# A change to a kernel

A Trainium2 kernel in raw Bass. Each change is traced through the code before it is run; then its result is given, and at the end why.

## The inputs

From the reference program:

~~~python
D_MODEL = 1024
BATCH = 1
SEQ = 1024
DEPTH = 1
DEC_BATCH = 8
DEC_SEQ = 1
PAST_LEN = 8192
PAGE_SIZE = 128
D_MIX = D_MODEL
CONV_CH = D_MIX // 2
GDN_HEADS = 4
GDN_HEAD_DIM = (D_MIX - CONV_CH) // GDN_HEADS
GDN_DIM = GDN_HEADS * GDN_HEAD_DIM
CONV_A_K = 3
CONV_QKV_K = 4
CHUNK = 64
N_META = 16
N_GROUPS = 4
EXPERTS_PER_GROUP = 8
N_EXPERTS = N_GROUPS * EXPERTS_PER_GROUP
TOP_K = 2
D_FF = 256
EPS = 1e-6
IN_SIZES = (CONV_CH, CONV_CH, CONV_CH, GDN_DIM, GDN_DIM, GDN_DIM, GDN_DIM, GDN_HEADS, GDN_HEADS)
N_IN = sum(IN_SIZES)
kernel_name = "hymba_conv_gdn_hmoe_step"
_drawn_inputs = setup_inputs
def setup_inputs(seed: int = 0) -> dict:
    key = jax.random.key(seed)
    ks = jax.random.split(key, 24)
    f32 = jnp.float32
    nrm = lambda k, shp, sc: jax.random.normal(k, shp, f32) * sc
    dt = jnp.exp(jax.random.uniform(ks[9], (DEPTH, GDN_HEADS), f32, math.log(1e-3), math.log(1e-1)))
    return {
        "x_prompt": nrm(ks[0], (BATCH, SEQ, D_MODEL), 1.0),
        "x_sample": nrm(ks[1], (DEC_BATCH, DEC_SEQ, D_MODEL), 1.0),
        "state_conv_a": nrm(ks[2], (DEPTH, DEC_BATCH, CONV_A_K - 1, CONV_CH), 1.0),
        "state_conv_qkv": nrm(ks[3], (DEPTH, DEC_BATCH, CONV_QKV_K - 1, 3 * GDN_DIM), 1.0),
        "state_ssm": nrm(ks[4], (DEPTH, DEC_BATCH, GDN_HEADS, GDN_HEAD_DIM, GDN_HEAD_DIM), 0.1),
        "meta_tokens": nrm(ks[5], (N_META, D_MODEL), 1.0),
        "norm_mix": 1.0 + nrm(ks[6], (DEPTH, D_MODEL), 0.02),
        "w_in": nrm(ks[7], (DEPTH, D_MODEL, N_IN), D_MODEL ** -0.5),
        "conv_a_w": nrm(ks[8], (DEPTH, CONV_A_K, CONV_CH), CONV_A_K ** -0.5),
        "conv_qkv_w": nrm(ks[10], (DEPTH, CONV_QKV_K, 3 * GDN_DIM), CONV_QKV_K ** -0.5),
        "a_log": jnp.log(jax.random.uniform(ks[11], (DEPTH, GDN_HEADS), f32, 1.0, 16.0)),
        "dt_bias": dt + jnp.log(-jnp.expm1(-dt)),
        "o_norm": 1.0 + nrm(ks[12], (DEPTH, GDN_HEAD_DIM), 0.02),
        "w_out": nrm(ks[13], (DEPTH, D_MIX, D_MODEL), D_MIX ** -0.5),
        "norm_ffn": 1.0 + nrm(ks[14], (DEPTH, D_MODEL), 0.02),
        "router_group_w": nrm(ks[15], (DEPTH, D_MODEL, N_GROUPS), D_MODEL ** -0.5),
        "router_group_b": nrm(ks[16], (DEPTH, N_GROUPS), 0.01),
        "router_expert_w": nrm(ks[17], (DEPTH, D_MODEL, N_EXPERTS), D_MODEL ** -0.5),
        "router_expert_b": nrm(ks[18], (DEPTH, N_EXPERTS), 0.01),
        "w_gate": nrm(ks[19], (DEPTH, N_EXPERTS, D_MODEL, D_FF), D_MODEL ** -0.5),
        "w_up": nrm(ks[20], (DEPTH, N_EXPERTS, D_MODEL, D_FF), D_MODEL ** -0.5),
        "w_down": nrm(ks[21], (DEPTH, N_EXPERTS, D_FF, D_MODEL), D_FF ** -0.5),
        "norm_final": 1.0 + nrm(ks[22], (D_MODEL,), 0.02),
    }
def setup_inputs(seed=0):
    import zlib
    import numpy as np
    out = dict(_drawn_inputs(seed))
    spreads = {}
    factors = {'o_norm': 3.777,
     'norm_ffn': 3.079,
     'router_group_b': 4.957,
     'router_expert_b': 4.272,
     'norm_final': 2.784}
    for name, (base, spread) in spreads.items():
        noise = np.random.default_rng([zlib.crc32(name.encode()), seed]).standard_normal(out[name].shape)
        drawn = base * np.exp(spread * noise) if base else spread * noise
        out[name] = __import__('jax').numpy.asarray(drawn.astype(out[name].dtype))
    for name, factor in factors.items():
        out[name] = (out[name] * factor).astype(out[name].dtype)
    return out
~~~

## The kernel

This version passes the check below. Parts that the changes do not touch are left out, as marked.

~~~python
import math
import concourse.bass as bass
from concourse import mybir
F32 = mybir.dt.float32
F32R = mybir.dt.float32r
I32 = mybir.dt.int32
U32 = mybir.dt.uint32
ALU = mybir.AluOpType
ACT = mybir.ActivationFunctionType
AX = mybir.AxisListType
P = 128
D = 1024
KD = D // P
SEQ, META, SAMPLES = 1024, 16, 8
PROMPT = SEQ + META
TOK = PROMPT + SAMPLES
ZC = 350
# ... lines 18 to 25 left out
KA, KQ = 3, 4
NBLK = 28
GRP, EPG, NE = 4, 8, 32
FF = 256
KF = FF // P
C = 128
# ... lines 32 to 36 left out
RLEN = 3 + PROMPT + SAMPLES * KQ
# ... lines 38 to 47 left out
        self.at = self.base
        self.count = 0
    def place(self, name, shape, dt=F32, at=None):
        size = 4
        for s in shape[1:]:
            size *= s
        where = self.at if at is None else at
        t = self.nc.alloc_sbuf_tensor_at(name, shape, dt, offset=where)
        assert where + size <= self.end, (name, where + size - self.end)
        self.next = (where + size + 31) // 32 * 32
        if at is None:
            self.at = self.next
        return t
# ... lines 61 to 64 left out
def later(i):
    return not isinstance(i, int) or i > 0
SPENT = (("x_in0", 48), ("x_in1", 48), ("x_in2", 48), ("norm_in", 16), ("ab_in", 16), ("w_landed0", 160),
# ... lines 68 to 83 left out
        self.sem, self.n, self.k = sem, n, k
    def at(self, done):
        return self.n * (done - 1) + self.k + 1
class Again:
    def __init__(self, sem, ended):
        self.sem, self.ended = sem, ended
    def at(self, value):
        return self.ended + value
# ... lines 92 to 104 left out
    def again_pair(self, name, n=2):
        return [self.again(f"{name}{k}") for k in range(n)]
    def rounds(self, name, n):
        return [Step(self(name), n, k) for k in range(n)]
    def pair(self, name, n=2):
        return [self(f"{name}{k}") for k in range(n)]
# ... lines 111 to 116 left out
    io = Shared()
    io.x, io.w_in, io.w_ab, io.conv_a, io.conv_q, io.hist_a, io.hist_q = x, w_in, w_ab, conv_a, conv_q, hist_a, hist_q
    io.ssm, io.a_log, io.dt_bias, io.o_norm, io.norm_mix, io.norm_ffn = ssm, a_log, dt_bias, o_norm, norm_mix, norm_ffn
    io.norm_ffn_t = norm_ffn_t
    io.norm_final, io.w_out, io.r_w, io.r_b, io.w_gate, io.w_up, io.w_down = (
        norm_final, w_out, r_w, r_b, w_gate, w_up, w_down)
    io.y, io.new_hist, io.new_ssm_prompt, io.new_ssm_sample = y, new_hist, new_ssm_prompt, new_ssm_sample
    b.psum = nc.alloc_psum_tensor("psum", [P, 8, 512], F32)
    b.h2_dram = nc.dram_tensor("h2_rows", (TOK, D), F32, kind="Internal").ap()
    b.ye = nc.dram_tensor("expert_rows", (2 * TOK, D), F32, kind="Internal").ap()
    b.ident = m.place("ident", [P, P])
    b.upto = m.place("upto", [P, P])
    b.before = m.place("before", [P, P])
# ... lines 130 to 153 left out
    m.at = (m.at + 63) // 64 * 64
    b.R1 = m.at
    front = front_parts(nc, m, s, b, io)
    layout(m, b)
    sample = sample_parts(nc, m, s, b, io)
# ... lines 159 to 162 left out
def bank4(ps, bank, m, n):
    return ps[0:m, bank, :].rearrange("p (h n) -> p h n", h=4)[:, :, 0:n]
# ... lines 165 to 168 left out
SB = 39
# ... lines 170 to 189 left out
    def step(ins):
        nonlocal n
        n += 1
        ins.then_inc(done, 1)
        pool.wait_ge(done, n)
    sel = nc.gpsimd.affine_select
    step(nc.gpsimd.memset(b.ident[:, :], 0.0))
    step(sel(out=b.ident[:, :], in_=b.ident[:, :], compare_op=ALU.not_equal, fill=1.0, base=0,
             pattern=[[-1, P]], channel_multiplier=1))
# ... lines 199 to 209 left out
    step(sel(out=b.upto[:, :], in_=b.upto[:, :], compare_op=ALU.is_ge, fill=0.0, base=0,
             pattern=[[1, P]], channel_multiplier=-1))
    step(sel(out=b.before[:, :], in_=b.before[:, :], compare_op=ALU.is_gt, fill=0.0, base=0,
             pattern=[[1, P]], channel_multiplier=-1))
    step(sel(out=b.negmask[:, :], in_=b.negmask[:, :], compare_op=ALU.is_ge, fill=NEG, base=0,
             pattern=[[1, P]], channel_multiplier=-1))
    step(sel(out=b.offmask[:, :, :], in_=b.offmask[:, :, :], compare_op=ALU.is_ge, fill=0.0, base=-SB,
             pattern=[[-SB, NS], [0, SB]], channel_multiplier=1))
    step(sel(out=b.valid[:, 8:9], in_=b.valid[:, 8:9], compare_op=ALU.is_gt, fill=0.0, base=LAST,
             pattern=[[0, 1]], channel_multiplier=-1))
    step(sel(out=b.real[:, :], in_=b.real[:, :], compare_op=ALU.is_gt, fill=0.0, base=LEN8,
             pattern=[[0, 1]], channel_multiplier=-1))
# ... lines 222 to 224 left out
def front_parts(nc, m, s, b, io):
    ps = b.psum
# ... lines 227 to 236 left out
    m.at = b.R1
# ... lines 238 to 242 left out
        at = m.at
# ... lines 244 to 246 left out
    raw = [m.place(f"raw{k}", [P, RLEN]) for k in two]
    b.acc_at = m.at
    acc = [m.place(f"acc{k}", [P, RLEN]) for k in range(3)]
    b.th_at = m.at
    th = [m.place(f"th{k}", [P, RLEN]) for k in two]
# ... lines 252 to 269 left out
    m.at = (m.at + 63) // 64 * 64
# ... lines 271 to 277 left out
    m.at = pool_a
# ... lines 279 to 291 left out
    m.at = max(m.at, end_a)
    m.at = (m.at + 63) // 64 * 64
    b.pool_b = pool_b = m.at
    ck, dt, at, er, nb = [], [], [], [], []
# ... lines 296 to 303 left out
    m.at = pool_i
# ... lines 305 to 309 left out
    m.at = pool_b
# ... lines 311 to 321 left out
    turned, hi_ok, lo_ok, wab_hi, wab_lo = s("turned"), s("hi_ok"), s("lo_ok"), s("wab_hi"), s("wab_lo")
    w_landed, wh_ok, wl_ok = s.pair("w_landed", 3), s("wh_ok"), s("wl_ok")
# ... lines 324 to 336 left out
    inv_ok, xt_ok, x_out = s("inv_ok"), s("xt_ok"), s("x_out")
# ... lines 338 to 362 left out
    b.wo, b.th = wo, th[1]
# ... lines 364 to 507 left out
        parts = make_constants(pool, nc, s, b)
# ... lines 509 to 533 left out
        def split(t):
            n = rows(t)
            for q in two:
                act.wait_ge(turned, 2 * t + q + 1)
                a_(hh[:, 4 * q:4 * q + 4, t * P:t * P + n], bank4(ps, turn_bank(t) + q, P, n),
                   ACT.Copy).then_inc(hi_ok, 1)
# ... lines 540 to 979 left out
    def tensor(pe):
        mm, tp = nc.tensor.matmul, nc.tensor.transpose
        def turn(t):
            n = rows(t)
            pe.wait_ge(normed, t + 1)
            if t >= 2:
                pe.wait_ge(lo_ok, 2 * (t - 2) + 2)
            for q in two:
                for j in range(4):
                    kk = 4 * q + j
                    ins = tp(ps[:, turn_bank(t) + q, j * P:j * P + n], hb[t % 2][0:n, kk * P:kk * P + P],
                             b.ident[0:n, 0:n])
                ins.then_inc(turned, 1)
# ... lines 993 to 1127 left out
        for k in range(4, len(UNITS)):
            unit(k)
            if k == 4:
                pe.wait_ge(ab_copied, 1)
                pe.wait_ge(scaled, 1)
                for t in range(10):
                    lo, n = (t * CH, length(t)) if t < NC else (PROMPT, SAMPLES)
# ... lines 1135 to 1171 left out
    b.C = b.B + 3 * small
    b.D = b.w_at + 4 * small - KD * small
    b.E = (b.acc_at + 4 * RLEN + 63) // 64 * 64 - 4 * small
    b.G = b.D + 2 * 24576
    b.J = b.inv_at + 2 * 4 * (KD - 1) * 256
    b.K = b.pool_a
    b.K1 = b.K + 4 * SAMPLES * H * P
    b.K2 = b.K1 + 3 * small
    b.L = b.pool_b
    assert b.C + 1664 <= b.D and b.D + KD * small <= b.E and b.E + 6 * small <= b.th_at and b.J + 1664 <= b.os_at
def sample_parts(nc, m, s, b, io):
    ps = b.psum
# ... lines 1184 to 1187 left out
    m.at = b.K2 + 2 * 768
# ... lines 1189 to 1198 left out
    pe1, pe2, pe3, pe4, scaled, mult = (s("s_vals"), s("s_products"), s("s_norms"), s("s_rows"), s("s_scaled"),
                                        s.pair("s_outer"))
# ... lines 1201 to 1209 left out
        def step(ins):
            n[0] += 1
            ins.then_inc(v, 1)
            dve.wait_ge(v, n[0])
# ... lines 1214 to 1220 left out
    def stored(eng):
        eng.wait_ge(s.again("s_state_out").sem, s.again("s_state_out").at(16))
    def spreads(dve):
        step = stepper(dve)
# ... lines 1225 to 1230 left out
        step = stepper(dve)
# ... lines 1232 to 1242 left out
        step = stepper(dve)
# ... lines 1244 to 1251 left out
        step = stepper(dve)
# ... lines 1253 to 1268 left out
    def scale(pool):
# ... lines 1270 to 1275 left out
    def norm(act):
        act.wait_ge(pe3, 1)
        nc.scalar.activation(rs[:, 0, :, :].rearrange("p b h -> p (b h)"), ps[:, 5, 0:SH], ACT.Ln,
                             scale=1.0 / P, bias=b.eps[:, :]).then_inc(a, 1)
        act.wait_ge(a, 1)
        nc.scalar.activation(rs[:, 1, :, :], rs[:, 0, :, :], ACT.Exp, scale=-0.5).then_inc(a, 1)
    def multiply_a(act):
        for k in range(HALF_S):
            act.wait_ge(pe4, k + 1)
            for h in range(H):
                ins = nc.scalar.activation(outer[:, k, h, :], ps[:, BANKS[k], h * P:h * P + P], ACT.Copy,
                                           scale=b.smp[:, H + h, k:k + 1])
# ... lines 1288 to 1327 left out
    f.load, f.store, f.stored, f.spreads, f.first = load, store, stored, spreads, first
    f.second, f.third = second, third
    f.y_ready, f.add, f.scale, f.norm, f.multiply_a, f.multiply_v = y_ready, add, scale, norm, multiply_a, multiply_v
# ... lines 1331 to 1337 left out
def route_parts(nc, m, s, b, io, sample):
    ps = b.psum
# ... lines 1340 to 1347 left out
    m.at = b.B
    xt = [m.place(f"xt{k}", [P, D]) for k in range(2)]
# ... lines 1350 to 1354 left out
    m.at = b.K1
# ... lines 1356 to 1358 left out
    m.at = b.J
# ... lines 1360 to 1362 left out
    m.at = (b.th_at + 63) // 64 * 64
# ... lines 1364 to 1374 left out
        r[name] = m.place("r_" + name, [P, k])
    one = m.place("r_one", [P, 8])
# ... lines 1377 to 1383 stand in the diff
    cmp_ = m.place("r_cmp", [P, 2 * T, NE])
    nov, incl, first, zero = (m.place("r_" + name, [P, NE]) for name in ("nov", "incl", "first", "zero"))
# ... lines 1386 to 1389 left out
    b.he_at = m.at
# ... lines 1391 to 1394 left out
    prod, turned, turned_c, logits, lg_ok, h2_out = (s("out_prod"), s("x1_turned"), s("x1_copied"), s("logits"),
                                                     s("lg_ok"), s.pair("h2_out"))
    y_hi_ok, y_lo_ok, w_hi_ok, w_lo_ok, rwf_ok = (s("y_hi_ok"), s("y_lo_ok"), s("wo_hi_ok"), s("wo_lo_ok"),
                                                  s("rwf_ok"))
    iota, vr, exped = s("r_iota"), s("r_vec"), s("r_exp")
# ... lines 1400 to 1407 stand in the diff
    def rows(t):
        return P if t < 8 else LAST
    def h2_stored(eng):
        eng.wait_ge(h2_out[0], 16 * 5)
        eng.wait_ge(h2_out[1], 16 * 4)
# ... lines 1413 to 1434 left out
    def sync(sp):
# ... lines 1436 to 1440 left out
        sp.dma_start(xt[1][:, :], io.x[P:2 * P, :]).then_inc(x_in[1], 16)
# ... lines 1442 to 1445 left out
        for t in range(1, T):
            n = rows(t)
            if t >= 2:
                sp.wait_ge(x1_ok, t - 1)
                sp.dma_start(xt[t % 2][0:n, :], io.x[t * P:t * P + n, :]).then_inc(x_in[t % 2], 16)
            if t == 3:
                load_pair(sp, 3)
            if t >= 1:
                k = rows(t - 1)
                sp.wait_ge(h2_ok, t)
# ... lines 1456 to 1473 stand in the diff
        kw = dict(allow_small_or_imprecise_dtypes=True)
        it(iw[:, :], pattern=[[-1, 8]], base=8, channel_multiplier=0, **kw)
        it(ib[:, :], pattern=[[1, OV]], base=1, channel_multiplier=0, **kw)
        it(ic[:, :], pattern=[[1, C]], base=0, channel_multiplier=0, **kw)
        it(thr[:, :], pattern=[[C, PARTS - 1]], base=C, channel_multiplier=0, **kw)
        for k in range(2):
            it(vals[:, 0, k, :], pattern=[[-P, T]], base=NOWHERE, channel_multiplier=-1, **kw)
            it(vals[:, 1, k, :], pattern=[[-P, T]], base=NOWHERE - k * TOK, channel_multiplier=-1, **kw)
# ... lines 1482 to 1493 stand in the diff
        def copy_turned(t):
            n = rows(t)
            for g in range(2):
                act.wait_ge(turned, 2 * t + g + 1)
                if t >= 1:
                    act.wait_ge(logits, t)
                a_(xtt[:, 4 * g:4 * g + 4, 0:n], bank4(ps, 4 + g, P, n), ACT.Copy).then_inc(turned_c, 1)
# ... lines 1501 to 1557 left out
        def step(ins):
            count[0] += 1
            ins.then_inc(vr, 1)
            dve.wait_ge(vr, count[0])
# ... lines 1562 to 1585 left out
        step = stepper(dve)
# ... lines 1587 to 1631 left out
        def place(t):
            dve.wait_ge(pos_ok, t + 1)
            tt(tmp2[:, :, :], o12[:, :, t, :], bc1(ps[:, 6, 0:NE], 2), ALU.mult).then_inc(rank_ok, 1)
            dve.wait_ge(rank_ok, t + 1)
            step(red(rank[:, :, t], tmp2[:, :, :], AX.X, ALU.add))
            if t >= 1:
                dve.wait_ge(tabled, t)
            tt(in_slot[:, :, :], bc(rank[:, :, t], C), bc1(ic[:, :], 2), ALU.is_equal).then_inc(slot_ok, 1)
# ... lines 1640 to 1682 left out
        count[0], vr = 0, s.again("r_vec_extra")
        def step(ins):
            count[0] += 1
            ins.then_inc(vr.sem, 1)
            dve.wait_ge(vr.sem, vr.at(count[0]))
# ... lines 1688 to 1719 left out
        def step(ins):
            count[0] += 1
            ins.then_inc(vr.sem, 1)
            dve.wait_ge(vr.sem, vr.at(count[0]))
# ... lines 1724 to 1728 left out
    def tensor(pe):
        mm = nc.tensor.matmul
        def turn(t):
            n = rows(t)
            pe.wait_ge(x1_ok, t + 1)
            if t >= 1:
                pe.wait_ge(turned_c, 2 * t)
                pe.wait_ge(lg_ok, t)
            for g in range(2):
                for k in range(4):
                    kk = 4 * g + k
                    ins = nc.tensor.transpose(ps[:, 4 + g, k * P:k * P + n], b.x1[0:n, t, kk * P:kk * P + P],
                                              b.ident[0:n, 0:n])
                ins.then_inc(turned, 1)
# ... lines 1743 to 1842 left out
def gather(pool, b, k, e, done=None):
    pool.indirect_dma_start(b.xg[k][:, :], None, b.h2_dram,
                            bass.IndirectOffsetOnAxis(ap=b.slot_rows[:, 0, e:e + 1].bitcast(U32), axis=0),
# ... lines 1846 to 1901 stand in the diff
        pool.wait_ge(q.outb_ok.sem, q.outb_ok.at(n + 1))
        pool.indirect_dma_start(b.ye, bass.IndirectOffsetOnAxis(ap=b.slot_rows[:, 1, e:e + 1].bitcast(U32), axis=0),
                                out[p][:, :], None, bounds_check=2 * TOK - 1, oob_is_err=False
                                ).then_inc(q.scattered.sem, 16)
    def turn(pe, q, k):
        for g in range(2):
            for j in range(4):
                kk = 4 * g + j
# ... lines 1910 to 1970 stand in the diff
        pe.wait_ge(he_lo_ok[x.p].sem, he_lo_ok[x.p].at(x.n))
# ... lines 1972 to 1978 stand in the diff
                                           start=(f == 0 and i == 0), stop=(f == KF - 1 and i == 2))
        ins.then_inc(x.q.down_ok.sem, 1)
    def weight(e):
        return b.slot_w[:, bass.ds(e, 1)]
    def weigh_a(act, q, p, n, e):
        act.wait_ge(q.down_ok.sem, q.down_ok.at(n + 1))
        if later(n):
            act.wait_ge(q.scattered.sem, q.scattered.at(16 * n))
        nc.scalar.activation(out[p][:, 0:512], ps[0:C, 4 + 2 * p, :], ACT.Copy, scale=weight(e)
                             ).then_inc(q.outa_ok.sem, 1)
    def weigh_b(dve, q, p, n, e):
        dve.wait_ge(q.down_ok.sem, q.down_ok.at(n + 1))
        if later(n):
            dve.wait_ge(q.scattered.sem, q.scattered.at(16 * n))
        nc.vector.tensor_scalar(out[p][:, 512:D], ps[0:C, 5 + 2 * p, :], weight(e), None, ALU.mult
# ... lines 1994 to 2022 stand in the diff
            body(0)
        with eng.Fori(1, OV // 2) as n:
            with eng.If_lt(eng.to_reg(2 * n), count):
                body(n)
        return count
    def all_scattered(eng, count):
        for p in range(2):
            eng.wait_ge(main[p].scattered.sem, main[p].scattered.at(16 * (NE // 2)))
        for n in range(OV // 2):
# ... lines 2032 to 2039 stand in the diff
        @block.sync
        def _(sp):
# ... lines 2042 to 2059 stand in the diff
            final.weights(sp)
            final.loads(sp)
            sp.wait_ge(b.state_out, 16)
            sp.wait_ge(b.hist_out, 16)
            sample.stored(sp)
        @block.gpsimd
# ... lines 2066 to 2085 stand in the diff
                if n + 1 < OV // 2:
# ... lines 2087 to 2093 stand in the diff
                    for p in range(2):
                        pool.wait_ge(more[p].scattered.sem, more[p].scattered.at(16 * (n + 1)))
        @block.scalar
# ... lines 2097 to 2111 stand in the diff
                        act.wait_ge(main[p].gu_ok.sem, main[p].gu_ok.at(NE // 2))
# ... lines 2113 to 2118 stand in the diff
                    weigh_a(act, more[p], p, n, NE + 2 * n + p)
            act.wait_ge(b.ove_ok.sem, b.ove_ok.at(1))
            act.wait_ge(b.extra_ok.sem, b.extra_ok.at(1))
            count = further(act, body)
# ... lines 2123 to 2125 left out
        def _(dve):
            front.vector(dve)
# ... lines 2128 to 2142 stand in the diff
                for p in range(2):
                    swiglu(dve, more[p], p, n)
                for p in range(2):
                    if not later(n):
                        dve.wait_ge(main[p].scattered.sem, main[p].scattered.at(16 * (NE // 2)))
                    weigh_b(dve, more[p], p, n, NE + 2 * n + p)
            further(dve, body)
# ... lines 2150 to 2180 stand in the diff
                    pe.wait_ge(more_gathered[p].sem, more_gathered[p].at(16 * (n + 1)))
                    if p == 1:
# ... lines 2183 to 2197 stand in the diff
def final_parts(nc, m, s, b, io):
    m.at = b.D
    y0 = [m.place(f"y0_{t}", [P, D]) for t in range(TILES)]
    y1 = [m.place(f"y1_{t}", [P, D]) for t in range(TILES)]
# ... lines 2202 to 2205 left out
    ps = b.psum
# ... lines 2207 to 2250 left out
    def scales(dve):
        dve.wait_ge(w_in.sem, w_in.at(16))
        def scale(t):
# ... lines 2254 to 2296 left out
def laid_out(inputs):
# ... lines 2298 to 2301 left out
    blocks = w_in[:, :NBLK * P].reshape(KD, P, NBLK, P)
# ... lines 2303 to 2356 left out
~~~

## The check

Each version is built for the chip and then run in the instruction-level simulator with its race detector on. The run must end, and the outputs must be finite and agree with the reference within bounds. A version can fail by a data race, a semaphore race, a deadlock, NaN or inf, wrong values, a read of memory that it has not written, or a refusal by the build. The simulator fills memory that was never written with NaN and refuses most reads of bytes that still belong to an earlier tile.

## Change 1, to the kernel above

~~~diff
--- before.py
+++ after.py
@@ -1377,7 +1377,7 @@
     mg, ms, m1, m2, d, sg, ed, den = (one[:, k:k + 1] for k in range(8))
     lx = m.place("r_lx", [P, GRP, EPG])
     assert m.at <= b.th_at + 4 * RLEN
-    b.xg = [m.place(f"xg{k}", [C, D], at=at) for k, at in enumerate((b.L + 24576, b.L + 28672, b.G, b.G + 4096))]
+    b.xg = [m.place(f"xg{k}", [C, D], at=at) for k, at in enumerate((b.L + 24576, b.L + 28672, b.G))]
     m.at = (b.th_at + 4 * RLEN + 63) // 64 * 64
     in_slot2 = m.place("r_in_slot2", [P, 2 * T, C])
     spread2 = m.place("r_spread2", [P, 2 * T, 3, OV])
@@ -1400,8 +1400,8 @@
     os_ok, cum_ok, pos_ok, rank_ok, slot_ok, tabled, total_ok = (
         s("r_os"), s("r_cum"), s("r_pos"), s("r_rank"), s("r_slot"), s("r_tabled"), s("r_total"))
     b.rows_ok, b.w_ok = s("r_rows_ok"), s("r_w_ok")
-    b.w_landed = s.pair("expert_w", 4)
-    b.gathered = s.pair("e_gathered", 4)
+    b.gu_landed, b.d_landed = s.pair("expert_gu", SLOTS), s.pair("expert_d", SLOTS)
+    b.gathered = s.pair("e_gathered", SLOTS)
     b.slots = expert_slots(m, b)
     b.yt_in = s.pair("yt_in", 3)
     count = [0]
@@ -1456,18 +1456,17 @@
                 sp.dma_start(b.h2_dram[(t - 1) * P:(t - 1) * P + k, :], h2[(t - 1) % 2][0:k, :]
                              ).then_inc(h2_out[(t - 1) % 2], 16)
         sp.wait_ge(prod, T)
-        load_expert(sp, b, io, 0, 0)
-        load_expert(sp, b, io, 1, 1, parts=(0, 1))
+        load_gate_up(sp, b, io, 0, 0)
+        load_down(sp, b, io, 0, 0)
+        load_gate_up(sp, b, io, 1, 1)
     def sync_more(sp):
         for k in range(2):
             sp.wait_ge(b.gathered[k], 16)
-        load_expert(sp, b, io, 1, 1, parts=(2,))
+        load_down(sp, b, io, 1, 1)
         sample.wait_added(sp)
-        load_expert(sp, b, io, 2, 2)
         sample.store(sp)
-        sample.stored(sp)
-        h2_stored(sp)
-        load_expert(sp, b, io, 3, 3)
+        load_gate_up(sp, b, io, 2, 2)
+        load_down(sp, b, io, 2, 2)
     def gpsimd(pool):
         pool.wait_ge(b.ya_out[0], 16 * 2)
         it = nc.gpsimd.iota
@@ -1482,12 +1481,12 @@
         nc.gpsimd.memset(cum[0][:, :], 0.0).then_inc(iota, 1)
         sample.scale(pool)
         pool.wait_ge(prod, T)
-        for k in range(4):
+        for k in range(SLOTS):
             nc.gpsimd.memset(b.xg[k][:, :], 0.0).then_inc(iota, 1)
-        pool.wait_ge(iota, 5)
+        pool.wait_ge(iota, SLOTS + 1)
         h2_stored(pool)
         pool.wait_ge(b.rows_ok, 1)
-        for k in range(4):
+        for k in range(SLOTS):
             gather(pool, b, k, k)
     def scalar(act):
         a_ = nc.scalar.activation
@@ -1846,56 +1845,74 @@
                             bounds_check=TOK - 1, oob_is_err=False).then_inc(b.gathered[k] if done is None else done, 16)
 def expert_slots(m, b):
     slots = []
-    for k, at in enumerate((b.D, b.D + 24576, b.L, b.K)):
-        slots.append((m.place(f"wg{k}", [P, KD, FF], at=at), m.place(f"wu{k}", [P, KD, FF], at=at + 8192),
-                      m.place(f"wd{k}", [P, KF, D], at=at + 16384)))
+    for k, at in enumerate((b.D, b.D + 24576, b.L)):
+        slots.append((m.place(f"wgu{k}", [P, 2, KD, FF], at=at), m.place(f"wgu_lo{k}", [P, 2, KD, FF], F32R, at=at),
+                      m.place(f"wd{k}", [P, KF, D], at=at + 16384),
+                      m.place(f"wd_lo{k}", [P, KF, D], F32R, at=at + 16384)))
     return slots
-def load_expert(eng, b, io, e, k, sem=None, parts=(0, 1, 2)):
-    wg, wu, wd = b.slots[k]
-    sem = b.w_landed[k] if sem is None else sem
+def load_gate_up(eng, b, io, e, k, sem=None):
+    wgu = b.slots[k][0]
+    sem = b.gu_landed[k] if sem is None else sem
     e1 = bass.ds(e, 1)
-    if 0 in parts:
-        eng.dma_start(wg[:, :, :], io.w_gate[e1].rearrange("a (p k) f -> (a p) k f", k=KD)).then_inc(sem, 16)
-    if 1 in parts:
-        eng.dma_start(wu[:, :, :], io.w_up[e1].rearrange("a (p k) f -> (a p) k f", k=KD)).then_inc(sem, 16)
-    if 2 in parts:
-        eng.dma_start(wd[:, :, :], io.w_down[e1].rearrange("a (f p) d -> (a p) f d", p=P)).then_inc(sem, 16)
+    eng.dma_start(wgu[:, 0, :, :], io.w_gate[e1].rearrange("a (p k) f -> (a p) k f", k=KD)).then_inc(sem, 16)
+    eng.dma_start(wgu[:, 1, :, :], io.w_up[e1].rearrange("a (p k) f -> (a p) k f", k=KD)).then_inc(sem, 16)
+def load_down(eng, b, io, e, k, sem=None):
+    wd = b.slots[k][2]
+    sem = b.d_landed[k] if sem is None else sem
+    eng.dma_start(wd[:, :, :], io.w_down[bass.ds(e, 1)].rearrange("a (f p) d -> (a p) f d", p=P)).then_inc(sem, 16)
+SLOTS = 3
+KH = 3
+KP = 2 * KH
+PLAIN = 2
 class StepSems:
     def __init__(self, q):
         self.turned, self.xt_ok, self.gu_ok, self.tanh_ok = q["turned"], q["xt_ok"], q["gu_ok"], q["tanh_ok"]
         self.ge_ok, self.he_ok, self.down_ok = q["ge_ok"], q["he_ok"], q["down_ok"]
+        self.he_turned, self.he_copied = q["he_turned"], q["he_copied"]
         self.outa_ok, self.outb_ok, self.scattered = q["outa_ok"], q["outb_ok"], q["scattered"]
 def expert_stage(nc, m, s, b, io, front, sample, route):
     ps = b.psum
     xg = b.xg
-    m.at = b.K + 24576
-    xt = [m.place(f"xgt{k}", [P, KD, C]) for k in range(2)]
+    m.at = b.K
+    w_hi = [[m.place(f"wgu_hi{p}{h}", [P, 2, KH, FF], F32R) for h in range(2)] for p in range(2)]
+    xt_f, xt_hi, xt_rest = [], [], []
+    for p in range(2):
+        at = m.at
+        xt_f.append(m.place(f"xgt{p}", [P, KD, C]))
+        xt_hi.append(m.place(f"xgt_hi{p}", [P, KP, C], F32R, at=at))
+        xt_rest.append(m.place(f"xgt_rest{p}", [P, KD - KP, C], at=at + 4 * KP * C))
     assert m.at <= b.L
     m.at = b.B
     out = [m.place(f"out{k}", [C, D]) for k in range(2)]
-    th = [m.place(f"thx{k}", [P, KF, C]) for k in range(2)]
-    ge = [m.place(f"ge{k}", [P, KF, C]) for k in range(2)]
+    th = [m.place(f"thx{k}", [C, FF]) for k in range(2)]
+    ge = [m.place(f"ge{k}", [C, FF]) for k in range(2)]
     assert m.at <= b.C
-    m.at = b.he_at
-    he = [m.place(f"he{k}", [P, KF, C]) for k in range(2)]
-    m.at = (b.G + 8192 + 63) // 64 * 64
+    m.at = b.G + 4096
+    xt_lo = [m.place(f"xgt_lo{k}", [P, KP, C], F32R) for k in range(2)]
     he_hi = [m.place(f"he_hi{k}", [P, KF, C], F32R) for k in range(2)]
     he_lo = [m.place(f"he_lo{k}", [P, KF, C], F32R) for k in range(2)]
-    m.at = (b.th_at + 4 * RLEN + 63) // 64 * 64
     wd_hi = [m.place(f"wd_hi{k}", [P, KF, D], F32R) for k in range(2)]
     assert m.at <= b.he_at
-    wd_lo = [m.place(f"wd_lo{k}", [P, KF, D], F32R, at=at + 16384)
-             for k, at in enumerate((b.D, b.D + 24576, b.L, b.K))]
-    names = "turned xt_ok gu_ok tanh_ok ge_ok he_ok down_ok outa_ok outb_ok scattered".split()
+    m.at = b.he_at
+    he = [m.place(f"he{k}", [C, FF]) for k in range(2)]
+    he_t = [m.place(f"he_t{k}", [P, KF, C]) for k in range(2)]
+    names = "turned xt_ok gu_ok tanh_ok ge_ok he_ok he_turned he_copied down_ok outa_ok outb_ok scattered".split()
     q = {n: s.again_pair("e_" + n) for n in names[:-1]}
     q["scattered"] = [Again(s(f"e_scattered{p}"), 0) for p in range(2)]
     gathered = b.gathered
     main = [StepSems({n: q[n][p] for n in names}) for p in range(2)]
-    qm = {n: s.again_pair("v_" + n) for n in names[:-1]}
+    blocks = NE // 2
+    final_count = dict(turned=blocks, xt_ok=2 * blocks, gu_ok=blocks, tanh_ok=blocks, ge_ok=blocks, he_ok=blocks,
+                       he_turned=blocks, he_copied=1, down_ok=blocks, outa_ok=blocks, outb_ok=blocks)
+    qm = {n: [Again(q[n][p].sem, q[n][p].ended + final_count[n]) for p in range(2)] for n in names[:-1]}
     qm["scattered"] = [Again(s(f"v_scattered{p}"), 0) for p in range(2)]
     more = [StepSems({n: qm[n][p] for n in names}) for p in range(2)]
     more_w, more_gathered = s.again_pair("v_w"), [Again(s(f"v_gathered{p}"), 0) for p in range(2)]
-    wd_hi_ok, wd_lo_ok, he_hi_ok, he_lo_ok = (s.again_pair("e_" + n) for n in ("wd_hi", "wd_lo", "he_hi", "he_lo"))
+    more_k = (NE % SLOTS, (NE + 1) % SLOTS)
+    wd_hi_ok, wd_lo_ok, he_hi_ok, he_lo_ok, xt_lo_ok = (
+        s.again_pair("e_" + n) for n in ("wd_hi", "wd_lo", "he_hi", "he_lo", "xt_lo"))
+    w_hi_ok = [s.again_pair(f"e_wgu_hi{h}") for h in range(2)]
+    w_lo_ok = [s.again_pair(f"e_wgu_lo{h}") for h in range(2)]
     b.ove_ok, b.extra_ok = s.again("r_ove_ok"), s.again("r_extra_ok")
     def scatter(pool, q, p, n, e):
         pool.wait_ge(q.outa_ok.sem, q.outa_ok.at(n + 1))
@@ -1910,61 +1927,108 @@
                 ins = nc.tensor.transpose(ps[:, 2 + g, j * P:j * P + C], xg[k][:, kk:kk + KD * (P - 1) + 1:KD],
                                           b.ident[0:C, 0:C])
         ins.then_inc(q.turned.sem, 1)
+    def rows_turned(lo, n):
+        return ps[:, 2:4, :].rearrange("p g n -> p (g n)")[:, lo * C:(lo + n) * C].rearrange("p (k c) -> p k c", c=C)
     def copy_turned(act, q, p, n):
         act.wait_ge(q.turned.sem, q.turned.at(n + 1))
         if later(n):
             act.wait_ge(q.gu_ok.sem, q.gu_ok.at(n))
         for g in range(2):
-            nc.scalar.activation(xt[p][:, 4 * g:4 * g + 4, :], bank4(ps, 2 + g, P, C), ACT.Copy
+            nc.scalar.activation(xt_f[p][:, 4 * g:4 * g + 4, :], rows_turned(4 * g, 4), ACT.Copy
                                  ).then_inc(q.xt_ok.sem, 1)
+    def turned_high(act, x):
+        act.wait_ge(x.q.turned.sem, x.q.turned.at(x.n + 1))
+        act.wait_ge(x.q.gu_ok.sem, x.q.gu_ok.at(x.n))
+        nc.scalar.activation(xt_hi[x.p][:, :, :], rows_turned(0, KP), ACT.Copy).then_inc(x.q.xt_ok.sem, 1)
+        nc.scalar.activation(xt_rest[x.p][:, :, :], rows_turned(KP, KD - KP), ACT.Copy).then_inc(x.q.xt_ok.sem, 1)
+    def turned_low(dve, x):
+        dve.wait_ge(x.q.xt_ok.sem, x.q.xt_ok.at(2 * x.n + 1))
+        nc.vector.tensor_tensor(xt_lo[x.p][:, :, :], rows_turned(0, KP), xt_hi[x.p][:, :, :].bitcast(F32), ALU.subtract
+                                ).then_inc(xt_lo_ok[x.p].sem, 1)
+    def half_of(w, h):
+        return w[:, :, KH * h:KH * h + KH, :]
+    def gate_up_high(act, x, h):
+        if h == 0:
+            act.wait_ge(b.gu_landed[x.k], 32 * (x.r + 1))
+            act.wait_ge(x.q.gu_ok.sem, x.q.gu_ok.at(x.n))
+        nc.scalar.activation(w_hi[x.p][h][:, :, :, :], half_of(b.slots[x.k][0], h), ACT.Copy
+                             ).then_inc(w_hi_ok[h][x.p].sem, 1)
+    def gate_up_low(dve, x, h):
+        dve.wait_ge(w_hi_ok[h][x.p].sem, w_hi_ok[h][x.p].at(x.n))
+        nc.vector.tensor_tensor(half_of(b.slots[x.k][1], h), half_of(b.slots[x.k][0], h),
+                                w_hi[x.p][h][:, :, :, :].bitcast(F32), ALU.subtract).then_inc(w_lo_ok[h][x.p].sem, 1)
+    def gate_up_bank(p):
+        return ps[0:C, p, :].rearrange("c (g f) -> c g f", g=2)
     def gate_up(pe, q, p, n, k):
         pe.wait_ge(q.xt_ok.sem, q.xt_ok.at(2 * n + 2))
-        for g in range(2):
-            for f in range(KF):
-                o = (g * KF + f) * P
-                for kk in range(KD):
-                    ins = nc.tensor.matmul(ps[:, p, o:o + C], b.slots[k][g][:, kk, f * P:f * P + P],
-                                           xt[p][:, kk, :], start=(kk == 0), stop=(kk == KD - 1))
+        for kk in range(KD):
+            ins = nc.tensor.matmul(gate_up_bank(p), xt_f[p][:, kk, :], b.slots[k][0][:, :, kk, :],
+                                   start=(kk == 0), stop=(kk == KD - 1))
         ins.then_inc(q.gu_ok.sem, 1)
+    def gate_up_in_parts(pe, x):
+        pe.wait_ge(x.q.xt_ok.sem, x.q.xt_ok.at(2 * x.n + 2))
+        pe.wait_ge(xt_lo_ok[x.p].sem, xt_lo_ok[x.p].at(x.n))
+        raw, low = b.slots[x.k][0], b.slots[x.k][1]
+        hi_x, lo_x = xt_hi[x.p], xt_lo[x.p]
+        for h in range(2):
+            pe.wait_ge(w_lo_ok[h][x.p].sem, w_lo_ok[h][x.p].at(x.n))
+            for j in range(KH):
+                kk = KH * h + j
+                hi_w, lo_w = w_hi[x.p][h][:, :, j, :], low[:, :, kk, :]
+                for i, (a, w) in enumerate(((hi_x, hi_w), (hi_x, lo_w), (lo_x, hi_w))):
+                    ins = nc.tensor.matmul(gate_up_bank(x.p), a[:, kk, :], w, start=(kk == 0 and i == 0),
+                                           stop=(kk == KP - 1 and i == 2))
+            if h == 0:
+                for kk in range(KP, KD):
+                    nc.tensor.matmul(gate_up_bank(x.p), xt_rest[x.p][:, kk - KP, :], raw[:, :, kk, :],
+                                     start=False, stop=False)
+        ins.then_inc(x.q.gu_ok.sem, 1)
     def tanh(act, q, p, n):
         act.wait_ge(q.gu_ok.sem, q.gu_ok.at(n + 1))
-        nc.scalar.activation(th[p][:, :, :], bank4(ps, p, P, C)[:, 0:KF], ACT.Tanh, scale=0.5).then_inc(q.tanh_ok.sem, 1)
+        nc.scalar.activation(th[p][:, :], ps[0:C, p, 0:FF], ACT.Tanh, scale=0.5).then_inc(q.tanh_ok.sem, 1)
     def swiglu(dve, q, p, n):
         dve.wait_ge(q.tanh_ok.sem, q.tanh_ok.at(n + 1))
-        g = bank4(ps, p, P, C)
-        nc.vector.scalar_tensor_tensor(ge[p][:, :, :], th[p][:, :, :], 1.0, g[:, 0:KF], ALU.add, ALU.mult
+        nc.vector.scalar_tensor_tensor(ge[p][:, :], th[p][:, :], 1.0, ps[0:C, p, 0:FF], ALU.add, ALU.mult
                                        ).then_inc(q.ge_ok.sem, 1)
         dve.wait_ge(q.ge_ok.sem, q.ge_ok.at(n + 1))
-        nc.vector.scalar_tensor_tensor(he[p][:, :, :], ge[p][:, :, :], 0.5, g[:, KF:2 * KF], ALU.mult, ALU.mult
+        nc.vector.scalar_tensor_tensor(he[p][:, :], ge[p][:, :], 0.5, ps[0:C, p, FF:2 * FF], ALU.mult, ALU.mult
                                        ).then_inc(q.he_ok.sem, 1)
+    def gated_turned(p):
+        return ps[:, p, 0:KF * C].rearrange("p (f c) -> p f c", f=KF)
+    def turn_gated(pe, q, p, n):
+        pe.wait_ge(q.he_ok.sem, q.he_ok.at(n + 1))
+        for f in range(KF):
+            ins = nc.tensor.transpose(ps[:, p, f * C:f * C + C], he[p][:, f * P:f * P + P], b.ident[0:C, 0:C])
+        ins.then_inc(q.he_turned.sem, 1)
+    def copy_gated(act, q, p, n):
+        act.wait_ge(q.he_turned.sem, q.he_turned.at(n + 1))
+        nc.scalar.activation(he_t[p][:, :, :], gated_turned(p), ACT.Copy).then_inc(q.he_copied.sem, 1)
     def down(pe, q, p, n, k):
-        pe.wait_ge(q.he_ok.sem, q.he_ok.at(n + 1))
+        pe.wait_ge(q.he_copied.sem, q.he_copied.at(n + 1))
         if later(n):
             pe.wait_ge(q.outa_ok.sem, q.outa_ok.at(n))
             pe.wait_ge(q.outb_ok.sem, q.outb_ok.at(n))
         for c in range(2):
             for f in range(KF):
-                ins = nc.tensor.matmul(ps[0:C, 4 + 2 * p + c, :], he[p][:, f, :],
+                ins = nc.tensor.matmul(ps[0:C, 4 + 2 * p + c, :], he_t[p][:, f, :],
                                        b.slots[k][2][:, f, c * 512:c * 512 + 512], start=(f == 0), stop=(f == KF - 1))
         ins.then_inc(q.down_ok.sem, 1)
-    def in_parts(x):
-        return not isinstance(x.e, int) or x.e >= 2
     def down_weight_high(act, x):
-        act.wait_ge(b.w_landed[x.k], 48 * (x.r + 1))
+        act.wait_ge(b.d_landed[x.k], 16 * (x.r + 1))
         act.wait_ge(x.q.down_ok.sem, x.q.down_ok.at(x.n))
-        if isinstance(x.e, int) and x.e < 4:
+        if x.j < 4:
             act.wait_ge(b.extra_ok.sem, b.extra_ok.at(1))
         nc.scalar.activation(wd_hi[x.p][:, :, :], b.slots[x.k][2][:, :, :], ACT.Copy).then_inc(wd_hi_ok[x.p].sem, 1)
     def down_weight_low(dve, x):
         dve.wait_ge(wd_hi_ok[x.p].sem, wd_hi_ok[x.p].at(x.n))
-        nc.vector.tensor_tensor(wd_lo[x.k][:, :, :], b.slots[x.k][2][:, :, :], wd_hi[x.p][:, :, :].bitcast(F32),
+        nc.vector.tensor_tensor(b.slots[x.k][3][:, :, :], b.slots[x.k][2][:, :, :], wd_hi[x.p][:, :, :].bitcast(F32),
                                 ALU.subtract).then_inc(wd_lo_ok[x.p].sem, 1)
-    def he_high(act, x):
-        act.wait_ge(x.q.he_ok.sem, x.q.he_ok.at(x.n + 1))
-        nc.scalar.activation(he_hi[x.p][:, :, :], he[x.p][:, :, :], ACT.Copy).then_inc(he_hi_ok[x.p].sem, 1)
-    def he_low(dve, x):
+    def gated_high(act, x):
+        act.wait_ge(x.q.he_turned.sem, x.q.he_turned.at(x.n + 1))
+        nc.scalar.activation(he_hi[x.p][:, :, :], gated_turned(x.p), ACT.Copy).then_inc(he_hi_ok[x.p].sem, 1)
+    def gated_low(dve, x):
         dve.wait_ge(he_hi_ok[x.p].sem, he_hi_ok[x.p].at(x.n))
-        nc.vector.tensor_tensor(he_lo[x.p][:, :, :], he[x.p][:, :, :], he_hi[x.p][:, :, :].bitcast(F32),
+        nc.vector.tensor_tensor(he_lo[x.p][:, :, :], gated_turned(x.p), he_hi[x.p][:, :, :].bitcast(F32),
                                 ALU.subtract).then_inc(he_lo_ok[x.p].sem, 1)
     def down_in_parts(pe, x):
         pe.wait_ge(wd_lo_ok[x.p].sem, wd_lo_ok[x.p].at(x.n))
@@ -1972,7 +2036,7 @@
         pe.wait_ge(x.q.outa_ok.sem, x.q.outa_ok.at(x.n))
         pe.wait_ge(x.q.outb_ok.sem, x.q.outb_ok.at(x.n))
         for f in range(KF):
-            parts = ((he_hi, wd_hi[x.p]), (he_hi, wd_lo[x.k]), (he_lo, wd_hi[x.p]))
+            parts = ((he_hi, wd_hi[x.p]), (he_hi, b.slots[x.k][3]), (he_lo, wd_hi[x.p]))
             for i, (h, w) in enumerate(parts):
                 for c in range(2):
                     ins = nc.tensor.matmul(ps[0:C, 4 + 2 * x.p + c, :], h[x.p][:, f, :], w[:, f, c * 512:c * 512 + 512],
@@ -1994,29 +2058,27 @@
                                 ).then_inc(q.outb_ok.sem, 1)
     def block_of(j, i=0):
         x = Shared()
-        x.e, x.p, x.n, x.k, x.r, x.q = 4 * i + j, j % 2, 2 * i + j // 2, j % 4, i + j // 4, main[j % 2]
-        x.last, x.last_n = main[1 - j % 2], 2 * i + (j + 1) // 2
+        x.j, x.e, x.p, x.n, x.k, x.r, x.q = j, 6 * i + j, j % 2, 3 * i + j // 2, j % 3, 2 * i + j // 3, main[j % 2]
+        x.last, x.last_n, x.parts = main[1 - j % 2], 3 * i + (j + 1) // 2, j >= PLAIN
         return x
-    def staggered(eng, front, mid, back):
+    def staggered(front, half, mid, back, loop):
+        def step(j, i=0):
+            if j + 2 < NE:
+                front(block_of(j + 2, i))
+            half(block_of(j, i))
+            if j + 1 < NE:
+                mid(block_of(j + 1, i), block_of(j + 2, i) if j + 2 < NE else None)
+            back(block_of(j, i), block_of(j + 2, i) if j + 2 < NE else None)
         front(block_of(0))
-        mid(block_of(0))
+        mid(block_of(0), None)
         front(block_of(1))
-        for j in range(4):
-            front(block_of(j + 2))
-            mid(block_of(j + 1))
-            back(block_of(j))
-        with eng.Fori(1, 7) as i:
-            for j in range(4):
-                front(block_of(j + 2, i))
-                mid(block_of(j + 1, i))
-                back(block_of(j, i))
-        for e in (30, 31):
-            front(block_of(e))
-            mid(block_of(e - 1))
-            back(block_of(e - 2))
-        mid(block_of(31))
-        back(block_of(30))
-        back(block_of(31))
+        for j in range(2):
+            step(j)
+        with loop(0, 4) as i:
+            for j in range(2, 8):
+                step(j, i)
+        for j in range(26, NE):
+            step(j)
     def further(eng, body):
         count = eng.to_reg(eng.value_load(b.ove[0:1, OV:OV + 1], min_val=0, max_val=OV))
         with eng.If_lt(eng.to_reg(0), count):
@@ -2032,8 +2094,6 @@
             with eng.If_lt(eng.to_reg(2 * n), count):
                 for p in range(2):
                     eng.wait_ge(more[p].scattered.sem, more[p].scattered.at(16 * (n + 1)))
-    def nothing(x):
-        pass
     final = final_parts(nc, m, s, b, io)
     stages = front
     with nc.Block() as block:
@@ -2042,18 +2102,36 @@
             front.sync(sp)
             route.sync(sp)
             route.sync_more(sp)
-            with sp.Fori(0, 7) as i:
-                for k in range(4):
-                    sp.wait_ge(main[k % 2].down_ok.sem, main[k % 2].down_ok.at(2 * i + k // 2 + 1))
-                    load_expert(sp, b, io, 4 * i + 4 + k, k)
+            def next_gate_up(j, i=0):
+                x = block_of(j, i)
+                sp.wait_ge(x.q.gu_ok.sem, x.q.gu_ok.at(x.n + 1))
+                load_gate_up(sp, b, io, x.e + SLOTS, x.k)
+            def next_down(j, i=0):
+                x = block_of(j, i)
+                sp.wait_ge(x.q.down_ok.sem, x.q.down_ok.at(x.n + 1))
+                load_down(sp, b, io, x.e + SLOTS, x.k)
+            next_gate_up(0)
+            for j in range(2):
+                next_gate_up(j + 1)
+                next_down(j)
+            with sp.Fori(0, 4) as i:
+                for j in range(2, 8):
+                    next_gate_up(j + 1, i)
+                    next_down(j, i)
+            for j in range(26, NE - SLOTS):
+                if j + 1 < NE - SLOTS:
+                    next_gate_up(j + 1)
+                next_down(j)
             def body(n):
                 for p in range(2):
                     if later(n):
                         sp.wait_ge(more[p].down_ok.sem, more[p].down_ok.at(n))
                     else:
-                        sp.wait_ge(main[p].down_ok.sem, main[p].down_ok.at(NE // 2 - 1))
+                        x = block_of(NE + p - SLOTS)
+                        sp.wait_ge(x.q.down_ok.sem, x.q.down_ok.at(x.n + 1))
                     e = sp.value_load(b.ove[0:1, bass.ds(2 * n + p, 1)], min_val=0, max_val=NE - 1)
-                    load_expert(sp, b, io, e, p, more_w[p].sem)
+                    load_gate_up(sp, b, io, e, more_k[p], more_w[p].sem)
+                    load_down(sp, b, io, e, more_k[p], more_w[p].sem)
             sp.wait_ge(b.ove_ok.sem, b.ove_ok.at(1))
             count = further(sp, body)
             all_scattered(sp, count)
@@ -2066,20 +2144,22 @@
         def _(pool):
             front.gpsimd(pool)
             route.gpsimd(pool)
-            for e in range(NE):
-                x = block_of(e)
-                if e == NE - 4:
+            for e in range(NE + 1):
+                if e == NE - SLOTS:
                     pool.wait_ge(b.ove_ok.sem, b.ove_ok.at(1))
                     pool.wait_ge(b.extra_ok.sem, b.extra_ok.at(1))
                     count = pool.to_reg(pool.value_load(b.ove[0:1, OV:OV + 1], min_val=0, max_val=OV))
-                if e < NE - 2:
+                if e < NE - 1:
+                    x = block_of(e)
                     pool.wait_ge(x.q.turned.sem, x.q.turned.at(x.n + 1))
-                if e + 4 < NE:
-                    gather(pool, b, x.k, e + 4)
-                elif e < NE - 2:
-                    with pool.If_lt(pool.to_reg(0), count):
-                        gather(pool, b, x.k, e + 4, more_gathered[x.k].sem)
-                scatter(pool, x.q, x.p, x.n, e)
+                    if e + SLOTS < NE:
+                        gather(pool, b, x.k, e + SLOTS)
+                    else:
+                        with pool.If_lt(pool.to_reg(0), count):
+                            gather(pool, b, x.k, e + SLOTS, more_gathered[e + SLOTS - NE].sem)
+                if e >= 1:
+                    x = block_of(e - 1)
+                    scatter(pool, x.q, x.p, x.n, e - 1)
             for p in range(2):
                 pool.wait_ge(main[p].scattered.sem, main[p].scattered.at(16 * (NE // 2)))
             for n in range(OV // 2):
@@ -2087,7 +2167,7 @@
                     with pool.If_lt(pool.to_reg(2 * n + 2), count):
                         for p in range(2):
                             pool.wait_ge(more[p].turned.sem, more[p].turned.at(n + 1))
-                            gather(pool, b, p, NE + 2 * n + 2 + p, more_gathered[p].sem)
+                            gather(pool, b, more_k[p], NE + 2 * n + 2 + p, more_gathered[p].sem)
                 with pool.If_lt(pool.to_reg(2 * n), count):
                     for p in range(2):
                         scatter(pool, more[p], p, n, NE + 2 * n + p)
@@ -2097,15 +2177,32 @@
         def _(act):
             front.scalar(act)
             route.scalar(act)
-            def back(x):
+            def front_(x):
+                if x.parts:
+                    turned_high(act, x)
+                else:
+                    copy_turned(act, x.q, x.p, x.n)
+            def half(x):
+                if x.parts:
+                    gated_high(act, x)
+                else:
+                    copy_gated(act, x.q, x.p, x.n)
+            def mid(x, y):
+                if x.j == 1:
+                    tanh(act, x.q, x.p, x.n)
+                    sample.stored(act)
+                    gate_up_high(act, y, 0)
+                else:
+                    if y is not None:
+                        gate_up_high(act, y, 0)
+                    if x.parts:
+                        down_weight_high(act, x)
+                    tanh(act, x.q, x.p, x.n)
+                if y is not None:
+                    gate_up_high(act, y, 1)
+            def back(x, y):
                 weigh_a(act, x.q, x.p, x.n, x.e)
-            def mid(x):
-                if in_parts(x):
-                    down_weight_high(act, x)
-                tanh(act, x.q, x.p, x.n)
-                if in_parts(x):
-                    he_high(act, x)
-            staggered(act, lambda x: copy_turned(act, x.q, x.p, x.n), mid, back)
+            staggered(front_, half, mid, back, act.Fori)
             def body(n):
                 for p in range(2):
                     if not later(n):
@@ -2113,6 +2210,8 @@
                     copy_turned(act, more[p], p, n)
                 for p in range(2):
                     tanh(act, more[p], p, n)
+                for p in range(2):
+                    copy_gated(act, more[p], p, n)
                 for p in range(2):
                     if not later(n):
                         act.wait_ge(main[p].scattered.sem, main[p].scattered.at(16 * (NE // 2)))
@@ -2128,15 +2227,26 @@
             route.vector(dve)
             sample.add(dve)
             route.vector_extra(dve)
-            def mid(x):
-                if in_parts(x):
+            def front_(x):
+                if x.parts:
+                    turned_low(dve, x)
+            def half(x):
+                if x.parts:
+                    gated_low(dve, x)
+            def mid(x, y):
+                if y is not None and x.j != 1:
+                    gate_up_low(dve, y, 0)
+                if x.parts:
                     down_weight_low(dve, x)
                 swiglu(dve, x.q, x.p, x.n)
-                if in_parts(x):
-                    he_low(dve, x)
-                if isinstance(x.e, int) and x.e == 1:
+                if x.j == 1:
                     route.vector_tables(dve)
-            staggered(dve, nothing, mid, lambda x: weigh_b(dve, x.q, x.p, x.n, x.e))
+                    gate_up_low(dve, y, 0)
+            def back(x, y):
+                weigh_b(dve, x.q, x.p, x.n, x.e)
+                if y is not None:
+                    gate_up_low(dve, y, 1)
+            staggered(front_, half, mid, back, dve.Fori)
             dve.wait_ge(b.ove_ok.sem, b.ove_ok.at(1))
             dve.wait_ge(b.extra_ok.sem, b.extra_ok.at(1))
             def body(n):
@@ -2150,31 +2260,39 @@
             final.scales(dve)
         @block.tensor
         def _(pe):
-            def front(x):
+            def front_(x):
                 if later(x.last_n):
                     pe.wait_ge(x.last.xt_ok.sem, x.last.xt_ok.at(2 * x.last_n))
+                if x.j > PLAIN:
+                    pe.wait_ge(xt_lo_ok[1 - x.p].sem, xt_lo_ok[1 - x.p].at(x.last_n - 1))
                 pe.wait_ge(gathered[x.k], 16 * (x.r + 1))
                 turn(pe, x.q, x.k)
-                if isinstance(x.e, int) and x.e == 0:
+                if x.j == 0:
                     route.idle_products(pe, 4)
                     route.totals(pe)
-            def mid(x):
-                if not later(x.e):
+            def half(x):
+                turn_gated(pe, x.q, x.p, x.n)
+            def mid(x, y):
+                if x.j == 0:
                     sample.multiplied(pe)
-                pe.wait_ge(b.w_landed[x.k], 48 * (x.r + 1))
-                gate_up(pe, x.q, x.p, x.n, x.k)
-                if isinstance(x.e, int) and x.e == 1:
+                pe.wait_ge(b.gu_landed[x.k], 32 * (x.r + 1))
+                if x.parts:
+                    gate_up_in_parts(pe, x)
+                else:
+                    gate_up(pe, x.q, x.p, x.n, x.k)
+                if x.j == 1:
                     route.tensor_extra(pe)
-            def back(x):
-                if isinstance(x.e, int) and x.e == 1:
+            def back(x, y):
+                if x.j == 1:
                     pe.wait_ge(b.extra_ok.sem, b.extra_ok.at(1))
-                if in_parts(x):
+                if x.parts:
                     down_in_parts(pe, x)
                 else:
+                    pe.wait_ge(b.d_landed[x.k], 16 * (x.r + 1))
                     down(pe, x.q, x.p, x.n, x.k)
             stages.tensor(pe)
             route.tensor(pe)
-            staggered(pe, front, mid, back)
+            staggered(front_, half, mid, back, pe.Fori)
             pe.wait_ge(b.ove_ok.sem, b.ove_ok.at(1))
             def body(n):
                 for p in range(2):
@@ -2183,15 +2301,17 @@
                         pe.wait_ge(more[0].xt_ok.sem, more[0].xt_ok.at(2 * n + 2))
                     elif later(n):
                         pe.wait_ge(more[1].xt_ok.sem, more[1].xt_ok.at(2 * n))
-                    turn(pe, more[p], p)
+                    turn(pe, more[p], more_k[p])
                 for p in range(2):
                     pe.wait_ge(more_w[p].sem, more_w[p].at(48 * (n + 1)))
-                    gate_up(pe, more[p], p, n, p)
+                    gate_up(pe, more[p], p, n, more_k[p])
+                for p in range(2):
+                    turn_gated(pe, more[p], p, n)
                 for p in range(2):
                     if not later(n):
                         pe.wait_ge(main[p].outa_ok.sem, main[p].outa_ok.at(NE // 2))
                         pe.wait_ge(main[p].outb_ok.sem, main[p].outb_ok.at(NE // 2))
-                    down(pe, more[p], p, n, p)
+                    down(pe, more[p], p, n, more_k[p])
             further(pe, body)
             final.sums(pe)
 SUMMED = (0, 2, 4, 6)
~~~

### Trace

1. The diff in order.
- `b.xg` drops to three tiles: L+24576, L+28672, G.
- `b.w_landed` (4) becomes `gu_landed` and `d_landed` (3 each); `gathered` goes from 4 to 3.
- `sync` and `sync_more` load experts 0, 1, 2, with `sample.stored` and `h2_stored` gone from that place.
- `gpsimd` does three memsets and three gathers.
- Slots hold `wgu`/`wgu_lo` and `wd`/`wd_lo` on the same bytes.
- `expert_stage` puts `w_hi` and `xgt` at K, `xt_lo`, `he_hi`, `he_lo`, `wd_hi` from G+4096, and `he`, `he_t` at `he_at`.
- The `qm` semaphores become continuations of `q`.
- Gate/up output is token-major; the gated rows are turned on PE into bank p.
- `block_of` has period 6 and `staggered` is rewritten; the SP, Pool, ACT, DVE and PE bodies follow it, and the overflow bodies use `more_k`.

2. Space. `wgu` is 2·8·256·4 = 16384 bytes and `wd` 8192, so a slot is 24576 and slot 1 ends at G. At K: four `w_hi` of 2·3·256·4 = 6144 make 24576, plus two `xgt` of 4096, the same 32768 as before. `xgt_hi` takes 3072 bytes and `xgt_rest` the other 1024. From G+4096: 6144 + 2048 + 2048 + 16384 ends at G+30720, which `assert m.at <= b.he_at` guards. `he` plus `he_t` take 4096 bytes at `he_at`, 2048 more than before; lines 1391-1394 are left out and whether anything sits there is not shown.

3. Can `w_hi` at K overwrite sample or h2 data, since SP's two waits went? ACT runs `sample.stored(act)` in `mid` for `x.j == 1`, before the first `gate_up_high`. For h2, Pool runs `h2_stored(pool)` before the gathers, PE waits `gathered`, and ACT waits `turned` in its first front. Both old conditions therefore precede ACT's first write.

4. Does the G area clash with routing scratch? `xt_lo[0]` (G+4096..7168) lies in the old `xg[3]` bytes. `xt_lo[1]` reaches G+10240, formerly guarded by `extra_ok`. Its first write is block 3 in step 1, after `vector_tables` on DVE; its chain through ACT needs PE's `turn(3)`, after `tensor_extra` on PE. `wd_hi` and `he_hi` follow `down_weight_high(2)`, which waits `extra_ok` because `x.j < 4`. What remains is other scratch whose addresses are left out.

5. Indices. `block_of(2)`: k=2, r=0, n=1, p=0, last_n=1. Middle, i=1, j=5: e=11, k=2, r=3, n=5, p=1, last_n=6, and blocks 0,2,...,10 are six. i=3, j=9: e=27, k=0, r=9, n=13. The prologue covers 0-1, the loop 2-25, the tail 26-31. SP's gate/up calls run j=0..28 and load 3..31, as do its down calls. All agree.

6. Slot reuse. `next_gate_up` waits the old block's `gu_ok`, which PE posts after reading raw and low parts; `gate_up_low` precedes that by `w_lo_ok`. `next_down` waits `down_ok`. Landing targets 32·(r+1) and 16·(r+1) need every DMA in full, since the next load is issued only after consumption.

7. Multi-buffer hazards. `gate_up_high` waits `gu_ok.at(x.n)`, the previous same-parity block, before rewriting both `w_hi` halves. `turned_high` waits the same value; `turned_low` follows by `xt_ok` 2n+1. `he_hi[p]` is rewritten after `he_turned`, which PE posts after the earlier down; the Trainium skill's TensorE page says matmuls complete in program order. Bank p is rewritten by the next gate/up only after `he_lo_ok` (or `he_copied`) met in the earlier down. PE's `front_` waits both `xt_ok` and, from block 3, `xt_lo_ok.at(last_n-1)`: block 3 waits 1, block 2's increment.

8. Deadlock, step 0: PE turns block 2, turns gated 0 (he_ok from the prologue), gates 1, runs `tensor_extra`, downs 0. ACT turns 2, copies gated 0, tanh 1, waits the sample store (SP issues it independently), then both high halves of 2. DVE finishes `vector_tables` after `tensor_extra`, then low half 0, `weigh_b(0)`, low half 1. Step 1's gate of 2 needs those, and also `xt_lo_ok` from DVE's `turned_low` of 2 and `gu_landed[2]` from SP's loads. A middle step j: PE's `gate_up(j+1)` needs `w_lo` half 1 from DVE's step j-1. Last step 31: no front, no mid, only half and back. Pool iteration j-1 gathers j+2 after scattering j-3, whose weighing was in step j-3. No cycle appears.

9. Overflow. `final_count`: `xt_ok` 32, `he_copied` 1 per parity (only blocks 0 and 1 are plain), the rest 16. These equal the main totals. `more_k` is (2, 0); SP waits down of blocks 29 (k=2) and 30 (k=0), and Pool gathers 32 and 33 into those slots after their turns. Reused semaphores fall from 46 to 42; new ones rise by one (9 against 8). `Again` allocation order is in left-out lines.

10. Operands. The f32r products use a 128-column stationary and a 512-column moving operand into one bank. `start` is only at kk=0, i=0, and `stop` only at kk=5, i=2, so one group covers the bank, with the plain remainder inside it. Each DVE instruction has at most one PSUM input. In-place `gate_up_low` reads and writes the same element addresses. KP=6 columns in parts plus 6 and 7 raw cover all eight.

11. Is there a bank conflict in the split of turned rows? `turned_high` first reads columns 0..767 (banks 2 and 3), increments, then reads 768..1023 in bank 3 for `xt_rest`. `turned_low` waits only `xt_ok.at(2 * x.n + 1)` and reads banks 2 and 3. So the ACT read of bank 3 and the DVE read of bank 3 are unordered. The Trainium skill's PSUM page counts simultaneous ScalarE and VectorE reads of one bank and quadrant as a collision. DVE reaches bank 3 only after 512 elements of bank 2, roughly 530 ns at 1x, by which time ACT's 256-column read (about 186 + 213 ns) would mostly be over, if it started promptly. Neither access writes, so there is no data dependence between them; only a detector counting read pairs would report it. This suspicion stays open.

12. Weighing. Every written buffer and counter traced has an ordering line. The riskiest new access is the bank 3 read pair, both reads, staggered by duration; its data side is closed by `xt_ok` and `xt_lo_ok` in PE's front. Next come the unseen scratch addresses near `he_at`. A pass is the more likely forecast; if it fails, a race in bank 3 or over scratch is the first candidate.

Verdict before the run: it passes the check (chance of passing: 64 in 100).

### Result

The version failed with a data race.

~~~text
PsumBankConflict: PSUM bank conflict (core 0): DVE READ(psum) and the earlier Activation READ(psum) both use PSUM bank 3, partitions 0-31, and nothing orders them: the earlier instruction is Activation instruction #517 and engine DVE is only synchronized with Activation instructions through #516.
Prior Instruction I-2678 : ACT Activation out=[dt.float32@xgt_rest0_248_set:[[256, 128], [1, 256]]] in=[dt.float32@psum_set+1792:[[4096, 128], [1, 256]], 0, 1, 0] func=ActivationFunctionType.Copy  update:S[x_in2]++1
Current Instruction I-4885 : DVE TensorTensor wait:S[x_in2]>=51 out=[dt.float32r@xgt_lo0_258_set:[[768, 128], [1, 768]]] in=[dt.float32@psum_set+1024:[[4096, 128], [1, 768]], dt.float32@xgt_hi0_247_set:[[768, 128], [1, 768]]] op=AluOpType.subtract  update:S[wab_hi]++1
~~~

## Trying a fix

Step 11 found it: DVE I-4885 waits only for `x_in2` at 51, which is `xt_ok.at(2 * x.n + 1)`, while ACT #517, I-2678, the `xgt_rest0` read of bank 3, posts 52. `turned_low` must also wait for that second increment.

~~~diff
--- before.py
+++ after.py
@@ -1943,5 +1943,5 @@
         nc.scalar.activation(xt_rest[x.p][:, :, :], rows_turned(KP, KD - KP), ACT.Copy).then_inc(x.q.xt_ok.sem, 1)
     def turned_low(dve, x):
-        dve.wait_ge(x.q.xt_ok.sem, x.q.xt_ok.at(2 * x.n + 1))
+        dve.wait_ge(x.q.xt_ok.sem, x.q.xt_ok.at(2 * x.n + 2))
         nc.vector.tensor_tensor(xt_lo[x.p][:, :, :], rows_turned(0, KP), xt_hi[x.p][:, :, :].bitcast(F32), ALU.subtract
                                 ).then_inc(xt_lo_ok[x.p].sem, 1)
~~~

Both ACT reads of banks 2 and 3 then precede the DVE read, and PE's next turn already waits for `xt_ok` and `xt_lo_ok`, so no later access slips in. `turned_high` issues both copies without a wait between them, so no deadlock arises, and no count or address moves. `gated_low` already follows the only ACT read of its bank. What remains is a fault that this early stop hid, likely in scratch addresses on left-out lines. Chance of passing: 80 in 100.

The patched version passed the check.

The run confirms that waiting for both copies removes the report and that no other fault which the check finds hid behind it; the patched version was not run on a chip. The patch cures the fault, giving up the overlap of the DVE subtract with ACT's `xgt_rest` copy. The forecast's "the only ACT read of its bank" is false: `tanh` reads `ps[0:C, p, 0:FF]` too, but `swiglu` waits `tanh_ok` before `gated_low`.

## Why change 1 failed

The rule that decides the case is in the Trainium skill's PSUM page: two engines may not access one bank and quadrant at once, reads against reads included, whatever the columns. Before the change only ACT's `copy_turned` read the turned rows, so no DVE read of that region existed to be ordered.

By the same page, overlapping reads on trn2 raise `PSUM_COLLISION` and mostly return wrong data. Harm on a chip is possible, not shown.

The trace in hindsight. Step 11 found the exact pair and then talked it down: "Neither access writes, so there is no data dependence between them; only a detector counting read pairs would report it." It let estimated durations stand in for an order and left the suspicion open.

That read against read is harmless beyond a detector was assumed unchecked, although the PSUM page, which the step itself cites, gives wrong data for such a collision. Whether the detector counts read pairs was left open, yet the forecast leaned on its not doing so.

Step 12 then ranked this below a pass, although the order is missing on every schedule. Its assurance about written buffers did not answer a hazard between reads. Its other candidate, scratch addresses near `he_at`, was no fault: the patched version keeps those placements and passed.

To carry over. When one engine's read of a PSUM region is split into several instructions, check that every piece touching a bank and quadrant that another engine accesses is ordered with that access, even if all accesses are reads of disjoint columns. Estimated durations are not an order.
